# A change to a kernel

A Trainium2 kernel in raw Bass. Each change is traced through the code before it is run; then its result is given, and at the end why.

## The inputs

From the reference program:

~~~python
D_MODEL = 1024
BATCH = 1
SEQ = 256
DEPTH = 2
DN_ALPHA = (2.0 * DEPTH) ** 0.25
DN_BETA = (8.0 * DEPTH) ** -0.25
LN_EPS = 1e-5
NEG_INF = -1e30
D_FF = 256 * ((8 * D_MODEL // 3 + 255) // 256)
MACARON_WEIGHT = 0.5
CONV_CH = D_MODEL
CONV_WIDTH = 31
SSM_D_INNER = D_MODEL
SSM_HEAD_DIM = 64
SSM_HEADS = SSM_D_INNER // SSM_HEAD_DIM
SSM_GROUPS = 4
SSM_HEADS_PER_GROUP = SSM_HEADS // SSM_GROUPS
SSM_STATE = 128
SSM_CONV_WIDTH = 4
SSM_CHUNK = 256
SSM_CONV_DIM = SSM_D_INNER + 2 * SSM_GROUPS * SSM_STATE
NSA_HEAD_DIM = 64
NSA_HEADS = D_MODEL // NSA_HEAD_DIM
NSA_KV_HEADS = 4
NSA_GQA = NSA_HEADS // NSA_KV_HEADS
CMP_LEN = 32
CMP_STRIDE = 16
CMP_HIDDEN = 2 * NSA_HEAD_DIM
SEL_BLOCK = 64
N_SELECT = 16
WINDOW = 512
Q_BLOCK = 64
FORCED_SCORE = 1e4
ROPE_THETA = 10000.0
N_BRANCH = 3
A_IN = 2 * CONV_CH
B_IN = 2 * SSM_D_INNER + 2 * SSM_GROUPS * SSM_STATE + SSM_HEADS
C_IN = NSA_HEADS * NSA_HEAD_DIM + 6 * NSA_KV_HEADS * NSA_HEAD_DIM + 3 * NSA_HEADS
def setup_inputs(seed=0):
    out = dict(first_inputs(seed))
    for name, value in second_inputs(seed + 1).items():
        if name != "x":
            out[name + "_2"] = value
    return out
def setup_inputs(seed=0):
    import zlib
    import numpy as np
    out = dict(_drawn_inputs(seed))
    spreads = {}
    factors = {'ada_b': 8.0,
     'conv_a_b': 8.0,
     'norm_a_g': 8.0,
     'norm_a_b': 8.0,
     'ssm_conv_b': 8.0,
     'ssm_a_log': 2.668,
     'ssm_d': 6.433,
     'ssm_norm_w': 8.0,
     'cmp_pe_k': 8.0,
     'cmp_pe_v': 8.0,
     'cmp_k_w1': 8.0,
     'cmp_k_w2': 8.0,
     'cmp_v_w1': 4.925,
     'cmp_v_w2': 4.173,
     'norm_mix_2': 3.054,
     'att_q_norm_2': 8.0,
     'att_k_norm_2': 8.0,
     'att_sinks_2': 61.792,
     'm_head_norm_2': 7.019}
    for name, (base, spread) in spreads.items():
        noise = np.random.default_rng([zlib.crc32(name.encode()), seed]).standard_normal(out[name].shape)
        drawn = base * np.exp(spread * noise) if base else spread * noise
        out[name] = __import__('jax').numpy.asarray(drawn.astype(out[name].dtype))
    for name, factor in factors.items():
        out[name] = (out[name] * factor).astype(out[name].dtype)
    return out
~~~

## The kernel

This version passes the check below. Parts that the changes do not touch are left out, as marked.

~~~python
from contextlib import ExitStack
import numpy as np
import concourse.bass as bass
from concourse import mybir
F32 = mybir.dt.float32
F32R = mybir.dt.float32r
BF16 = mybir.dt.bfloat16
ALU = mybir.AluOpType
ACT = mybir.ActivationFunctionType
AX = mybir.AxisListType.X
P = 128
S = 256
D = 1024
ND = D // P
DEPTH = 2
RING = 9
HIGH = 3
FF = 2816
NF = FF // P
FF2 = 4096
NF2 = FF2 // P
TAPS_A, TAPS_B = 31, 4
# ... lines 23 to 62 left out
def mix1(i):
    if i < C_CK:
        return i - C_MIX
    if i < C_PA:
        return C_CK - C_MIX + [gate_a(n) for n in (6, 7)].index(i)
    if i < C_ATT:
        return FRONT + [gate_b(n) for n in range(8)].index(i)
    if i >= C_PC:
        return FRONT + 16 + i - C_SPLIT
    return FRONT + 8 + [gate_c(n) for n in range(8)].index(i)
# ... lines 73 to 86 left out
    at, out = 0, {}
# ... lines 88 to 92 left out
PAR1 = offsets([("ada_b", 72), ("ada_next", 16), ("ln_g", 24), ("ln_b", 24), ("aw", ND * TAPS_A), ("ab", 8), ("ag", 8), ("abb", 8),
# ... lines 94 to 96 left out
CON = offsets([("ident", 128), ("mean", 128), ("ones", 128), ("neg", 128), ("tri", 384), ("eps", 1), ("eps2", 1),
# ... lines 98 to 101 left out
def constants():
    f = np.float32
    p = np.arange(P)
    con = np.zeros((P, CON["all"]), f)
# ... lines 106 to 114 left out
    put(con, CON, "eps", np.full((P, 1), 1e-5, f))
# ... lines 116 to 123 left out
    for par in range(2):
# ... lines 125 to 180 left out
SIGNALS1 = dict(
    layer_done=1, par=16, umod=24, uhi=36, ulo=36, hi=6 * NF + MIX1, lo=4 * NF, lo_m=MIX1 - FRONT, lo_g=2 * NF + FRONT,
    aside=16, back=16, whole=24, based=3, pairs=6, silu=2 * NF, hid=2 * NF, hidhi=2 * NF, hidlo=2 * NF, resid=24, mu=4, cent=32,
    sq=40, var=5, sd=5, sg=8, glu=8, copied=23, aconv=8, xconv=16, xsilu=16, kpe=2, rotp=12, rope=12,
# ... lines 185 to 187 left out
SIGNALS2 = dict(
# ... lines 189 to 191 left out
    umod=16, uhi=16, ulo=16, hi=2 * NF2 + MIX2, lo=NF2, lo_g=NF2 + MIX2, vtt=1, vtc=1)
# ... lines 193 to 197 left out
def memory(nc, ctx):
    def sb(name, n, dt=F32):
        return ctx.enter_context(nc.sbuf_tensor(name, [P, n], dt))
    def typed_twice(name, n):
        with nc.sbuf_tensor(name, [P, n], F32) as whole:
# ... lines 203 to 220 left out
    ap_ = sb("ap", ND * (S + TAPS_A - 1))
    ac, acr = typed_twice("ac", ND * S)
# ... lines 223 to 235 left out
    m.con = sb("con", CON["all"])
    m.con_of = lambda name, n=P, at=0: m.con[:, CON[name] + at:CON[name] + at + n]
    m.conb = sb("conb", max(CON1["all"], CON2["all"]))
    m.par = sb("par", PAR1["all"])
# ... lines 240 to 252 left out
    m.sq = tiles(eb[:], ND)
# ... lines 254 to 256 left out
    m.apad = tiles(ap_[:], ND)
# ... lines 258 to 260 left out
    m.ac = tiles(ac[:], ND)
    m.oT = m.ac
# ... lines 263 to 286 left out
    m.sums = small[:, 444:452].rearrange("p (b r) -> p b r", b=2)
# ... lines 288 to 295 left out
    m.sq_a = m.gate_a
# ... lines 297 to 305 left out
    m.sd, m.rs = st[:, 0:256], st[:, 256:512]
# ... lines 307 to 310 left out
    m.qk_raw = [ac[:, i * 256:(i + 1) * 256] for i in range(5)]
# ... lines 312 to 331 left out
    m.ps = ctx.enter_context(nc.psum_tensor("ps", [P, 8, 512], F32))
    return m
def chunk_of(m, i):
    at = ((m.first + i) % RING) * 1024
# ... lines 336 to 339 left out
    at = ((m.first + i) % HIGH) * 1024
    return m.high[:, at:at + 1024]
def low_of(m, i):
    at = ((m.first + i) % RING) * 1024
    return m.low[:, at:at + 1024]
def product3(mm, out, m, i, k, xh, xl, start, stop, cols=(0, P), **kw):
    a, b = k * P + cols[0], k * P + cols[1]
    hi, lo = high_of(m, i)[:, a:b], low_of(m, i)[:, a:b]
    mm(out, hi, xh, start=start, stop=False, **kw)
    mm(out, hi, xl, start=False, stop=False, **kw)
    return mm(out, lo, xh, start=False, stop=stop, **kw)
def two(ps, bank, a=0, n=256):
    return ps[:, bank, a:a + 2 * n].rearrange("p (n t) -> p n t", n=2)
def stream_weights(sp, m, source, stream):
    def load(c, it=0):
        src = source[bass.ds(c + it * RING, 1)].rearrange("a p n -> (a p) n")
        slot = stream.slot(0, c)
        sp.wait_ge(stream.done, stream.done_value(0, c - RING, it))
        sp.dma_start(m.ring[:, slot * 1024:(slot + 1) * 1024], src).then_inc(stream.landed[slot], 16)
# ... lines 359 to 380 left out
def tensor1(nc, t, m, sem, stream, ada):
    ps, con = m.ps, m.con_of
    landed, done = stream.landed, stream.done
    mm = nc.tensor.matmul
    def layer(l):
        m.first = stream.first(l)
        at = lambda name, k: l * SIGNALS1[name] + k
# ... lines 388 to 400 left out
        def accumulate_ones(bank, src, signal, k0, ones):
            for n in range(ND):
                t.wait_ge(sem[signal], at(signal, k0 + n + 1))
                last = mm(ps[:, bank, 0:S], ones, src[:, n], start=n == 0, stop=n == ND - 1)
            return last
        def layer_norm(at, src, sq, mu_bank, var_bank, resid_k):
            accumulate_ones(mu_bank, src, resid_k[0], resid_k[1], con("mean")).then_inc(sem["mu"], 1)
            rms(at[0], sq, var_bank)
        def rms(k, sq, bank):
            accumulate_ones(bank, sq, "sq", 8 * k, con("mean")).then_inc(sem["var"], 1)
        def ffn(q, cb):
            if q == 1:
                t.wait_ge(sem["sd"], at("sd", 4))
            for b in range(4):
                mm(ps[:, b, :], m.zero[:, 0:P], m.zero[:], start=True, stop=False, skip_group_check=True)
            def up(i, f, fk):
                for c in range(2):
                    t.wait_ge(sem["lo"], at("lo", 2 * NF * q + 2 * fk + c + 1))
# ... lines 419 to 422 left out
            def up_first(i):
                t.wait_ge(sem["lo"], at("lo", 2 * NF * q + 2))
# ... lines 425 to 432 left out
                t.wait_ge(sem["lo_g"], at("lo_g", q * (NF + FRONT) + fk + 1))
                t.wait_ge(sem["hidlo"], at("hidlo", q * NF + fk + 1))
                for n in range(ND):
                    x = product3(mm, ps[:, n // 2, (n % 2) * S:(n % 2 + 1) * S], m, i, n, m.hidhi[:, f % 3],
                                 m.hidlo[:, f % 3], start=False, stop=last, skip_group_check=True)
                    if last and n in (1, 3, 5):
                        x.then_inc(sem["pairs"], 1)
                x.then_inc(done, 1)
            up_first(cb)
            with t.Fori(0, 3) as it:
                for j in range(6):
                    up(cb + 2 + 3 * j, 1 + j, 6 * it + 1 + j)
                    if j == 5:
                        column_sums(t, mm, m, ada, ada.summed_group(l, q, it))
                    down(cb + 4 + 3 * j, j, 6 * it + j)
            for f in range(19, NF):
                up(cb + 3 * f - 1, f, f)
                down(cb + 3 * f + 1, f - 1, f - 1)
            down(cb + 65, 21, 21, last=True)
        ffn(0, C_FFN0)
        layer_norm((0,), m.h, m.u, 4, 5, ("resid", 0))
        modulation_rows(t, mm, m, ada, ada.group(l, 1))
        unit = lambda j: 4 + j % 4
        j = 0
        for n in range(8):
            if n >= 4:
                t.wait_ge(sem["glu"], at("glu", n - 3))
            elif n == 3:
                t.wait_ge(sem["sg"], at("sg", 1))
            if n == 0:
                low_made(C_GLU + 1)
                for k in range(ND):
                    t.wait_ge(sem["ulo"], at("ulo", 8 + k + 1))
                    for c in range(2):
                        last = product3(mm, ps[:, unit(3 * c), c * S:(c + 1) * S], m, C_GLU + c, k, m.uhi[:, k], m.ulo[:, k],
                                        start=k == 0, stop=k == ND - 1, skip_group_check=True)
                        if k == ND - 1:
                            last.then_inc(done, 1)
            else:
                project(C_GLU + 2 * n, ps[:, unit(j), 0:S]).then_inc(done, 1)
                project(C_GLU + 2 * n + 1, ps[:, unit(j), S:2 * S]).then_inc(done, 1)
            if n == 2:
                t.wait_ge(ada.rows, l + 1)
                modulation_columns(nc, m).then_inc(ada.mixed, 1)
            j += 1
        for n in range(12):
            if n < 4:
                t.wait_ge(sem["glu"], at("glu", n + 5))
            else:
                t.wait_ge(sem["copied"], at("copied", n - 3))
            project(C_XBC + 2 * n, ps[:, unit(j), 0:S]).then_inc(done, 1)
            project(C_XBC + 2 * n + 1, ps[:, unit(j), S:2 * S]).then_inc(done, 1)
            j += 1
        t.wait_ge(sem["copied"], at("copied", 9))
        project(C_SMALL, ps[:, unit(j), 0:S]).then_inc(done, 1)
        j += 1
        for n in range(8):
            t.wait_ge(sem["copied"], at("copied", 10 + n))
            project(C_Q + 2 * n, ps[:, unit(j), 0:S]).then_inc(done, 1)
# ... lines 492 to 501 stand in the diff
            j += 1
        for n in range(4):
            t.wait_ge(sem["copied"], at("copied", 20 + n))
            for c in range(2):
                last = mm(ps[:, unit(j), c * S:(c + 1) * S], c1("rot"), m.qr[:, 2 * n + c], start=True, stop=True)
            last.then_inc(sem["rotp"], 1)
            j += 1
        for b in range(2):
            if b == 1:
                t.wait_ge(sem["sd"], at("sd", 2))
            t.wait_ge(sem["copied"], at("copied", 22 + b))
            for c in range(2):
                for a in range(2):
                    last = nc.tensor.transpose(ps[:, b, a * S + c * P:a * S + (c + 1) * P],
                                               m.v_t[:, b, c, a * P:(a + 1) * P], con("ident"))
            last.then_inc(sem["vtt"], 1)
        def project_gate_a(n):
            if n == 0:
                t.wait_ge(sem["xconv"], at("xconv", NXB))
                for a in range(2):
                    mm(ps[:, 2, S + 64 * a:S + 64 * a + 64], m.gates_t[:, a * P:(a + 1) * P],
                       m.con[64:128, CON["ident"] + 64:CON["ident"] + 128], start=True, stop=True)
            elif n >= 2:
                t.wait_ge(sem["gcopy"], at("gcopy", n - 1))
            project(gate_a(n), ps[:, 2 + n % 2, 0:S]).then_inc(done, 1)
        for n in range(4):
            project_gate_a(n)
        def out_product(i, out, src):
            t.wait_ge(landed[stream.slot(l, i)], landed_at(i))
            for k in range(ND):
                last = mm(out, chunk_tile(m, i, k), src[:, k], start=k == 0, stop=k == 7)
            last.then_inc(done, 1)
        def project_a(n):
            if n == 0:
                t.wait_ge(sem["gcopy"], at("gcopy", 8))
                t.wait_ge(sem["anorm"], at("anorm", 8))
                for q in range(2):
                    for k in range(8):
                        mm(ps[:, 0, S + 8 * q + k:S + 8 * q + k + 1], m.ada_mixed[q][:, k * P:(k + 1) * P],
                           con("ones", 1), start=True, stop=True)
            out_product(C_PA + n, ps[:, n, 0:S], m.ac)
        for b in range(2):
            for g in range(4):
                t.wait_ge(sem["rope"], at("rope", 4 * b + g + 1))
                src = m.kraw[:, b, g // 2]
                mm(ps[:, unit(j), 0:S], c1("dup", P, (g % 2) * P), src, start=True, stop=True)
                mm(ps[:, unit(j), S:2 * S], c1("rdup", P, (g % 2) * P), src, start=True, stop=True)\
                    .then_inc(sem["rotp"], 1)
                j += 1
                if b == 0 and g == 3:
                    project_gate_a(4)
                elif b == 1 and g == 1:
                    project_gate_a(5)
        t.wait_ge(sem["rope"], at("rope", 9))
        for b in range(2):
            t.wait_ge(sem["kpe"], at("kpe", b + 1))
            for c in range(2):
                i = C_CK + 2 * b + c
                t.wait_ge(landed[stream.slot(l, i)], landed_at(i))
# ... lines 561 to 602 left out
        for h in range(4):
            if h == 0:
                t.wait_ge(sem["kcmp"], at("kcmp", 1))
            elif h == 1:
                t.wait_ge(sem["vbc"], at("vbc", 1))
            elif h == 2:
# ... lines 609 to 627 left out
        for a in range(2):
            t.wait_ge(sem["xdt"], at("xdt", 2 * a + 2))
            for h in range(16):
                lo = 64 * (h % 2)
                o = (h // 2) * 16
                last = mm(ps[:, unit(j + h % 2), o:o + CMP], m.qr[lo:lo + 64, h // 2, a * P:(a + 1) * P],
                          kcmp[lo:lo + 64, h // 4], start=True, stop=True)
# ... lines 635 to 653 left out
        for h in range(16):
# ... lines 655 to 659 left out
            if h < 15:
# ... lines 661 to 665 left out
                elif r == 1:
                    t.wait_ge(sem["cbm"], at("cbm", g + 1))
                elif r == 2:
# ... lines 669 to 683 left out
            elif r == 2:
                t.wait_ge(sem["arg"], at("arg", 4 * g + 2))
                out_product(C_SSM + 3 * g + 1, ps[:, unit(j), 0:S], m.ac)
                j += 1
            elif r == 3:
# ... lines 689 to 706 left out
        def scores(i):
# ... lines 708 to 711 left out
            for r in range(4):
                h = 4 * g + r
                lo = 64 * (h % 2)
                last = mm(score_view(ps, i, a)[:, place_of(r)], m.qr[lo:lo + 64, h // 2, a * P:(a + 1) * P],
                          m.kr[lo:lo + 64, b, g, 0:kl], start=True, stop=True)
# ... lines 717 to 768 left out
        rms(2, m.sq, 0)
# ... lines 770 to 773 left out
        for i in range(16):
# ... lines 775 to 781 left out
            elif i % 2 == 0 and i <= 10:
                t.wait_ge(sem["outm"], at("outm", 8 + i // 2))
                gate_product(2 + i // 2, 1)
            elif i % 2 == 1:
# ... lines 786 to 796 left out
            elif i == 15:
# ... lines 798 to 832 left out
def scalar1(nc, a, m, sem, stream, ada, par_source, aside, con_source, con_b, next_hi):
    ps, con = m.ps, m.con_of
    landed, done = stream.landed, stream.done
    act = nc.scalar.activation
    def layer(l):
        m.first = stream.first(l)
        at = lambda name, k: l * SIGNALS1[name] + k
        landed_at = lambda i, rounds=0: stream.landed_value(l, i, rounds)
        done_at = lambda i, rounds=0: stream.done_value(l, i, rounds)
        par = lambda name, at=0, n=1: m.par[:, PAR1[name] + at:PAR1[name] + at + n]
# ... lines 843 to 850 left out
        def high_u(i, dst):
            for n in range(ND):
                a.wait_ge(sem["umod"], at("umod", 8 * i + n + 1))
                act(dst[:, n], m.u[:, n], ACT.Identity, bias=m.entry[:, 32 * i + 8 + n:32 * i + 9 + n])\
                    .then_inc(sem["uhi"], 1)
        def whole_h(i):
            for n in range(ND):
                a.wait_ge(sem["whole"], at("whole", 8 * i + n + 1))
                last = act(m.h[:, n], m.h[:, n], ACT.Identity, bias=m.entry[:, 32 * i + 24 + n:32 * i + 25 + n])
# ... lines 860 to 893 left out
        def squares(k, src, dst, signal, k0, var_bank, park=False):
            for n in range(ND):
                a.wait_ge(sem[signal], at(signal, k0 + n + 1))
                act(dst[:, n], src[:, n], ACT.Square).then_inc(sem["sq"], 1)
            if park:
                a.dma_start(aside, src).then_inc(sem["aside"], 16)
            a.wait_ge(sem["var"], at("var", k + 1))
            act(m.sd, ps[:, var_bank, 0:S], ACT.Sqrt, bias=con("eps", 1)).then_inc(sem["sd"], 1)
        if l == 0:
            first_highs(C_FFN0)
        ffn(0, C_FFN0)
        squares(0, m.ac, m.u, "cent", 0, 5, park=True)
        high_u(1, m.uhi)
        j = 0
        for n in range(8):
            later_high(C_GLU + 2 * n + 3)
            a.wait_ge(done, done_at(C_GLU + 2 * n + 1))
            if n >= 4:
                a.wait_ge(sem["glu"], at("glu", n - 3))
            act(m.sg[:, n % 4], ps[:, bank(j if n > 0 else 3), S:2 * S], ACT.Sigmoid).then_inc(sem["sg"], 1)
            if n == 0:
                a.wait_ge(ada.used, ND * (ada.group(l, 1) + 1))
                act(m.ada_rows, ps[:, 2, 0:S], ACT.Copy).then_inc(ada.rows, 1)
            later_high(C_GLU + 2 * n + 4)
            j += 1
        copied = sem["copied"]
        for n in range(8):
            later_high(C_XBC + 2 * n + 3)
            a.wait_ge(done, done_at(C_XBC + 2 * n + 1))
            act(m.xpad[:, 2 * n:2 * n + 2, TAPS_B - 1:], two(ps, bank(j)), ACT.Copy).then_inc(copied, 1)
            later_high(C_XBC + 2 * n + 4)
            j += 1
        for n in range(4):
            later_high(C_Z + 2 * n + 3)
            a.wait_ge(done, done_at(C_Z + 2 * n + 1))
            act(m.z[:, 2 * n:2 * n + 2], two(ps, bank(j)), ACT.Silu).then_inc(copied, 1)
            later_high(C_Z + 2 * n + 4)
            j += 1
        a.wait_ge(done, done_at(C_SMALL))
        act(m.gates_t, ps[64:128, bank(j), 0:S], ACT.Sigmoid)
        act(m.dtraw, ps[0:16, bank(j), 0:S], ACT.Identity, bias=par("dtb")[0:16]).then_inc(copied, 1)
        later_high(C_SMALL + 3)
        j += 1
        for n in range(4):
            later_high(C_Q + 2 * n + 3)
            a.wait_ge(done, done_at(C_Q + 2 * n + 1))
            act(m.qr[:, 2 * n:2 * n + 2], two(ps, bank(j)), ACT.Copy, scale=0.125).then_inc(copied, 1)
            later_high(C_Q + 2 * n + 4)
            j += 1
        for b, dst in enumerate((m.kc, m.vc)):
            later_high(C_KC + 2 * b + 3)
            a.wait_ge(done, done_at(C_KC + 2 * b + 1))
            for par_ in range(2):
                for nxt in range(2):
                    last = act(dst[64 * nxt:64 * nxt + 64, par_::2, 0:S - nxt],
                               two(ps[64 * par_:64 * par_ + 64], bank(j))[:, :, nxt:S], ACT.Copy)
            last.then_inc(copied, 1)
            later_high(C_KC + 2 * b + 4)
            j += 1
        act(m.dtw[:, 0], m.dtraw, ACT.Abs)
# ... lines 954 to 971 stand in the diff
            later_high(C_VS + 2 * b + 4)
            j += 1
        for n in range(ND):
            a.wait_ge(sem["anrs"], at("anrs", n + 1))
            act(m.ac[:, n], m.ac[:, n], ACT.Silu, scale=par("ag", n), bias=par("abb", n)).then_inc(sem["anorm"], 1)
        for b in range(2):
            a.wait_ge(sem["vtt"], at("vtt", b + 1))
            act(m.vt[:, b], two(ps, b), ACT.Copy)
        def high_after(i, before):
            a.wait_ge(landed[stream.slot(l, i)], landed_at(i))
            a.wait_ge(done, done_at(before))
            high(i)
        def keep_gate_a(n):
            a.wait_ge(done, done_at(gate_a(n)))
            if n == 0:
                act(m.gates, ps[:, 2, S:S + P].rearrange("p (a c) -> p a c", a=2)[:, :, 0:48], ACT.Copy)
            act(m.gate_a[:, n], ps[:, 2 + n % 2, 0:S], ACT.Copy).then_inc(sem["gcopy"], 1)
        for n in range(NXB):
            if n % 2 == 0 and n < 12:
                keep_gate_a(n // 2)
                if n < 6:
                    high_after(gate_a(n // 2 + 3), gate_a(n // 2))
                elif n >= 8:
                    high_after(gate_a(n // 2 + 2), gate_a(n // 2))
            a.wait_ge(sem["xconv"], at("xconv", n + 1))
            act(m.xc[:, n], m.xc[:, n], ACT.Silu).then_inc(sem["xsilu"], 1)
        j += 12
        a.wait_ge(done, done_at(C_CV + 1))
        act(m.gk, ps[:, bank(j), 0:60], ACT.Gelu_apprx_tanh)
        for r in range(4):
            last = act(m.gr[:, :, r, 0:CMP], ps[:, bank(j), 64:124].rearrange("p (g n) -> p g n", g=4),
                       ACT.Gelu_apprx_tanh)
        last.then_inc(sem["gelu"], 1)
        j += 1
        keep_gate_a(6)
        a.wait_ge(sem["kc1"], at("kc1", 1))
        act(m.kcr, ps[:, bank(j), 0:60], ACT.Copy).then_inc(sem["kcr"], 1)
        j += 3
        keep_gate_a(7)
        a.drain()
        act(m.gate_a[:], m.gate_a[:], ACT.Sigmoid).then_inc(sem["outsg"], 1)
        j += 4
        for n in range(2):
            high_after(gate_b(n), gate_a(7))
        j += 1
        a.wait_ge(sem["acs"], at("acs", 1))
        act(m.nacs, ps[:, bank(j), 0:32], ACT.Copy, scale=-1.0)
        act(m.ident_r, m.con[0:16, CON["ident"]:CON["ident"] + 16], ACT.Copy)
        act(m.decay_hi, ps[0:16, bank(j), S:2 * S], ACT.Copy).then_inc(sem["acsc"], 1)
        j += 5
        s_unit = j + 4
        def decayed(h):
            a.wait_ge(sem["arg"], at("arg", h + 1))
            act(m.ee[:, h % 2], m.ee[:, h % 2], ACT.Exp).then_inc(sem["ee"], 1)
        def square_y(n0, n1):
            for n in range(n0, n1):
                a.wait_ge(sem["ysil"], at("ysil", n + 1))
                act(m.sq[:, n], m.yb[:, n], ACT.Square).then_inc(sem["sq"], 1)
        decayed(0)
        for h in range(16):
# ... lines 1032 to 1039 left out
            if h % 2 == 1:
# ... lines 1041 to 1046 left out
                elif n == 6:
# ... lines 1048 to 1059 left out
        a.wait_ge(sem["var"], at("var", 3))
        act(m.sd, ps[:, 0, 0:S], ACT.Sqrt, bias=con("eps", 1)).then_inc(sem["sd"], 1)
        def exps(i):
# ... lines 1063 to 1066 left out
            for r in range(4):
                last = act(m.e[:, i % 2, r, 0:P * (k + 1)], score_view(ps, i, k)[:, r], ACT.Exp,
                           bias=m.nmx[:, i % 2, r:r + 1], accum_out=m.sums[:, i % 2, r:r + 1])
# ... lines 1070 to 1084 left out
        def keep_gate(n, bank_):
            a.wait_ge(done, done_at(gate_c(n)))
            act(m.gate_c[:, n], ps[:, bank_, 0:S], ACT.Copy).then_inc(sem["gcopy"], 1)
# ... lines 1088 to 1091 left out
        for i in range(16):
            if i + 1 < 16:
                exps(i + 1)
            if i % 2 == 0 and i <= 10:
# ... lines 1096 to 1099 left out
                elif n == 7:
                    a.dma_start(m.h, aside).then_inc(sem["back"], 16)
# ... lines 1102 to 1120 left out
        squares(3, m.h, m.u, "cent", 16, 1)
# ... lines 1122 to 1124 left out
            a.dma_start(m.par[:], par_source[l + 1]).then_inc(sem["par"], 16)
        squares(4, m.h, m.u, "cent", 24, 5)
    a.dma_start(m.par[:], par_source[0]).then_inc(sem["par"], 16)
# ... lines 1128 to 1149 left out
def affine(nc, v, m, i, g, b):
    tt, ts = nc.vector.tensor_tensor, nc.vector.tensor_scalar
    e = lambda k: m.entry[:, 32 * i + 8 * k:32 * i + 8 * k + 8]
    sc1 = m.sc1[:, 8 * i:8 * i + 8]
    ts(sc1, m.mod[:, 24 * i + 8:24 * i + 16], 1.0, None, ALU.add)
    ts(e(2), g, ALPHA, None, ALU.mult)
    ts(e(3), b, ALPHA, None, ALU.mult)
# ... lines 1157 to 1162 left out
def vector1(nc, v, m, sem, stream, ada, squared):
    ps, con = m.ps, m.con_of
    landed, done = stream.landed, stream.done
    tt, ts, stt = nc.vector.tensor_tensor, nc.vector.tensor_scalar, nc.vector.scalar_tensor_tensor
    def layer(l):
        m.first = stream.first(l)
        at = lambda name, k: l * SIGNALS1[name] + k
        landed_at = lambda i, rounds=0: stream.landed_value(l, i, rounds)
        done_at = lambda i, rounds=0: stream.done_value(l, i, rounds)
        par = lambda name, at=0, n=1: m.par[:, PAR1[name] + at:PAR1[name] + at + n]
# ... lines 1173 to 1175 left out
        def low(i, count):
            v.wait_ge(sem["hi"], at("hi", count))
            tt(low_of(m, i), chunk_of(m, i), high_of(m, i), ALU.subtract).then_inc(sem["lo"], 1)
        def half_gate(i):
            g = m.mod[:, (3 * i + 2) * 8:(3 * i + 3) * 8]
            ts(g, g, 0.5, None, ALU.mult)
# ... lines 1182 to 1184 left out
        def enter(i, src):
            for n in range(ND):
                stt(m.u[:, n], src[:, n], m.entry[:, 32 * i + n:32 * i + n + 1], m.rs_h[:], ALU.mult, ALU.mult)\
# ... lines 1188 to 1191 left out
        def low_of_u(i, n):
            v.wait_ge(sem["uhi"], at("uhi", (0, 8, 28)[i] + n + 1))
            hi = (m.uhi if i == 1 else m.uhi_ffn)[:, n]
            stt(m.ulo[:, n], m.u[:, n], m.entry[:, 32 * i + 8 + n:32 * i + 9 + n], hi, ALU.add, ALU.subtract)\
                .then_inc(sem["ulo"], 1)
        def whole_h(i):
            for n in range(ND):
                stt(m.h[:, n], m.h[:, n], m.entry[:, 32 * i + 16 + n:32 * i + 17 + n], m.rs_h[:], ALU.mult, ALU.mult)\
                    .then_inc(sem["whole"], 1)
        def residual(k0, i, place, ready, lows):
            v.wait_ge(sem["based"], at("based", i + 1))
            for n in range(ND):
                ready(n)
                lows(n)
                stt(m.h[:, n], place(n), gate(i, n), m.h[:, n], ALU.mult, ALU.add).then_inc(sem["resid"], 1)
        def centre(k, src, bank_, k0, dst=None):
            v.wait_ge(sem["mu"], at("mu", k + 1))
            for n in range(ND):
                tt((src if dst is None else dst)[:, n], src[:, n], ps[:, bank_, 0:S], ALU.subtract).then_inc(sem["cent"], 1)
        def inverse_root(k, rs=m.rs):
            v.wait_ge(sem["sd"], at("sd", k + 1))
            nc.vector.reciprocal(rs, m.sd)
            v.drain()
        def norm(at, bank_, dst=None):
            centre(at[0], m.h, bank_, 0, dst)
# ... lines 1217 to 1222 left out
        def ffn(q, cb, keep, next_low):
# ... lines 1224 to 1253 left out
                low(cb + 3 * f + 3, HIGHS * q + 3 * f + 4)
                hidden_low(f, f)
                if f == 19:
                    low(cb + 3 * f + 5, HIGHS * q + 3 * f + 6)
            keep()
            hidden(21, 21)
            hidden_low(21, 21)
            def ready(n):
                if n in (0, 2, 4):
                    v.wait_ge(sem["pairs"], at("pairs", 3 * q + n // 2 + 1))
                elif n == 6:
                    v.wait_ge(done, done_at(cb + 65))
            def lows(n):
                if n == 0:
                    next_low(0)
                    next_low(1)
            residual(16 * q, 2 * q, lambda n: ps[:, n // 2, (n % 2) * S:(n % 2 + 1) * S], ready, lows)
            next_low(2)
        def keep_first():
            v.wait_ge(sem["par"], at("par", 16))
            tt(m.mod[:, 16:40], m.raw[:], par("ada_b", 16, 24), ALU.add)
            v.drain()
            half_gate(0)
            affine(nc, v, m, 1, par("ln_g", 0, 8), par("ln_b", 0, 8))
        def keep_mixed():
            v.wait_ge(ada.mixed, l + 1)
            tt(m.mod[:, 40:48].rearrange("p (j a) -> p j a", a=2),
               ps[:, 3, 0:S].rearrange("p (a j r) -> p j a r", a=2, j=4)[:, :, :, 0],
               par("ada_b", 40, 8).rearrange("p (j a) -> p j a", a=2), ALU.add)
            v.drain()
        def mix_group(it, k, bank_):
            g = ada.group(l, 1, it)
            tile = (m.ada, m.ada_late)[it - 1][k]
            sums = ps[:, bank_:bank_ + 2, :]
            wide = lambda t: t.rearrange("p (b n) -> p b n", b=2)
            c = m.cvec[:, k:k + 1]
            v.wait_ge(ada.landed[k], 16 * (g + 1))
            if k == 0:
                last = ts(sums, wide(tile), c, None, ALU.mult)
            else:
                last = stt(sums if k < ND - 1 else wide(m.ada_mixed[it - 1]), wide(tile), c, sums, ALU.mult, ALU.add)
            last.then_inc(ada.used, 1)
        def keep_last():
            tt(m.mod[:, 64:72], m.raw[:, 0:8], par("ada_b", 64, 8), ALU.add)
            tt(m.mod[:, 0:16], m.raw[:, 8:24], par("ada_next", 0, 16), ALU.add)
            nc.vector.tensor_copy(m.ln_last[:, 0:8], par("ln_g", 16, 8))
            nc.vector.tensor_copy(m.ln_last[:, 8:16], par("ln_b", 16, 8))
            v.drain()
            v.nop().then_inc(sem["layer_done"], 1)
            half_gate(2)
            affine(nc, v, m, 0, m.ln_last[:, 0:8], m.ln_last[:, 8:16])
        if l == 0:
            for c in range(HIGH):
                first_low(0, c)
        ffn(0, C_FFN0, keep_first, lambda c: None)
        norm((0, 0), 4, m.ac)
        enter(1, m.ac)
        nc.vector.memset(m.apad[:, :, 0:TAPS_A - 1], 0.0)
        nc.vector.memset(m.xpad[:, :, 0:TAPS_B - 1], 0.0)
# ... lines 1313 to 1322 stand in the diff
                    if k == 0:
                        ts(sums(n), src[:, n, 0:S], par(w, n * taps), par(b, n), ALU.mult, ALU.add)
                    elif k < taps - 1:
                        stt(sums(n), src[:, n, k:k + S], par(w, n * taps + k), sums(n), ALU.mult, ALU.add)
# ... lines 1327 to 1346 stand in the diff
            if n == 4:
                centre(1, m.ac, 0, 8)
        inverse_root(1)
        for n in range(ND):
            tt(m.ac[:, n], m.ac[:, n], m.rs, ALU.mult).then_inc(sem["anrs"], 1)
        j = 31
        def both(t, n=2, k=S):
            return t.rearrange("p (a t) -> p a t", a=1).to_broadcast([P, n, k])
        cos, sin = c1("cos", S), c1("sin", S)
        for n in range(4):
            v.wait_ge(sem["rotp"], at("rotp", n + 1))
            q, tmp = m.qr[:, 2 * n:2 * n + 2], m.sg[:, 2 * (n % 2):2 * (n % 2) + 2]
            tt(tmp, two(ps, bank(j)), both(sin), ALU.mult)
            tt(q, q, both(cos), ALU.mult)
            v.drain()
            tt(q, q, tmp, ALU.add).then_inc(sem["rope"], 1)
            j += 1
        for n in range(8):
            v.wait_ge(sem["rotp"], at("rotp", 5 + n))
            k, tmp = m.kr[:, n // 4, n % 4], m.sg[:, n % 4]
            tt(tmp, ps[:, bank(j), S:2 * S], sin, ALU.mult)
            tt(k, ps[:, bank(j), 0:S], cos, ALU.mult)
            v.drain()
            tt(k, k, tmp, ALU.add).then_inc(sem["rope"], 1)
            j += 1
        j += 2
        v.wait_ge(sem["dtexp"], at("dtexp", 1))
        log1p(nc, v, m.dtw[:, 1], m.dtw[:, 0], m.dtw[:, 2], m.dtw[:, 3], m.dtw[:, 4])
        ts(m.dtw[:, 0], m.dtraw, 0.0, None, ALU.max)
        v.drain()
        tt(m.dtw[:, 3], m.dtw[:, 3], m.dtw[:, 0], ALU.add)
        v.drain()
        ts(m.dtw[:, 4], m.dtw[:, 3], m.aexp[0:16], -1.0, ALU.mult, ALU.mult).then_inc(sem["dtv"], 1)
        v.drain()
        v.wait_ge(sem["kc2"], at("kc2", 1))
        g4 = lambda t: t.rearrange("p (g n) -> p g n", g=4)
        ends = lambda t: both(t[:, 31:S:16], 4, CMP)
        tmp = m.sg[:, 0, 0:60]
        tt(g4(tmp), g4(ps[:, bank(j), 0:60]), ends(sin), ALU.mult)
        tt(g4(m.kcmp), g4(m.kcr), ends(cos), ALU.mult)
        v.drain()
        tt(m.kcmp, m.kcmp, tmp, ALU.add).then_inc(sem["kcmp"], 1)
        j += 1
        v.wait_ge(sem["vb"], at("vb", 1))
        for r in range(4):
            last = nc.vector.tensor_copy(m.vb[32 * r:32 * r + 32, :, r // 2, (r % 2) * 64:(r % 2) * 64 + 64],
                                         ps[32 * r:32 * r + 32, bank(j), 0:256].rearrange("p (g d) -> p g d", g=4))
        last.then_inc(sem["vbc"], 1)
        j += 1
        def add_branch(branch, n, y, chunk):
            g = (m.gate_b, m.gate_c)[branch - 1][:, n]
            if n == 0:
                v.wait_ge(sem["outsg"], at("outsg", 1 + branch))
            v.wait_ge(done, done_at(chunk))
            tt(g, y, g, ALU.mult)
            v.drain()
            tt(m.merged[:, n], m.merged[:, n], g, ALU.add).then_inc(sem["outm"], 1)
        def first_branch(n, chunk, b):
            v.wait_ge(done, done_at(chunk))
# ... lines 1406 to 1442 left out
        def exponent(h):
# ... lines 1444 to 1446 left out
            ts(m.ee[:, h % 2, 0:S], ps[:, b, 0:S], m.nacs[:, h:h + 1], 0.0, ALU.add, ALU.min)
            ts(m.ee[:, h % 2, S:S + P], ps[:, b, P:S], m.nacs[:, 16 + h:17 + h], 0.0, ALU.add, ALU.min)\
                .then_inc(sem["arg"], 1)
        def skip_and_gate(n0, n1):
            for n in range(n0, n1):
                v.wait_ge(sem["yh"], at("yh", 4 * (n // 2) + 4))
                stt(m.yb[:, n], m.xc[:, n], par("dsk", n), ps[:, n // 2, (n % 2) * S:(n % 2 + 1) * S], ALU.mult, ALU.add)
# ... lines 1454 to 1464 left out
        def compressed_factors():
# ... lines 1466 to 1475 left out
            ts(m.cst[:, 1, 0], m.cst[:, 1, 0], con("valid", 1), None, ALU.mult)
# ... lines 1477 to 1483 left out
        for h in range(16):
# ... lines 1485 to 1498 left out
            elif h == 3:
                affine(nc, v, m, 2, par("ln_g", 8, 8), par("ln_b", 8, 8))
            elif h == 4:
                compressed_factors()
            elif h == 6:
# ... lines 1504 to 1508 left out
            elif h == 14:
# ... lines 1510 to 1521 left out
        def weights(i):
# ... lines 1523 to 1525 left out
            nc.vector.reciprocal(f, m.sums[:, i % 2])
# ... lines 1527 to 1531 left out
            for r in range(4):
                p = m.e[:, i % 2, r, 0:P * (a + 1)]
                last = ts(p, p, f[:, r:r + 1], None, ALU.mult)
# ... lines 1535 to 1545 left out
        for n in range(ND):
            stt(m.yb[:, n], m.yb[:, n], par("nw", n), m.rs, ALU.mult, ALU.mult).then_inc(sem["bnorm"], 1)
        for i in range(16):
# ... lines 1549 to 1553 left out
            elif i in (1, 3, 5, 7):
# ... lines 1555 to 1574 left out
        def lows(n):
            if n in range(1, 6):
                low_mix(C_SPLIT + 6 + n)
            elif n == 6:
# ... lines 1579 to 1589 left out
    v.wait_ge(sem["par"], 16)
# ... lines 1591 to 1595 left out
    for n in range(ND):
        stt(m.h[:, n], m.h[:, n], m.ln_last[:, n:n + 1], m.rs_h[:], ALU.mult, ALU.mult).then_inc(sem["whole"], 1)
    for n in range(ND):
        v.wait_ge(squared, n + 1)
        ts(m.h[:, n], m.h[:, n], m.ln_last[:, 8 + n:9 + n], None, ALU.add)
def gpsimd1(nc, g, m, sem, stream, ada, ada_source):
# ... lines 1602 to 1612 left out
    def layer(l):
        m.first = stream.first(l)
        at = lambda name, k: l * SIGNALS1[name] + k
# ... lines 1616 to 1648 left out
        late = {20: 0, 22: 1, 24: 2, 26: 3, 27: 4, 29: 5, 35: 6, 37: 7}
        for n, i in enumerate(range(C_MIX, C_CK)):
# ... lines 1651 to 1654 left out
            elif n in late:
                load_late(late[n])
        g.wait_ge(ada.used, (third + 1) * ND)
        for b, (src, pe) in enumerate(((m.kc, "pek"), (m.vc, "pev"))):
            g.wait_ge(sem["copied"], at("copied", 18 + b))
            for q in range(16):
                last = nc.gpsimd.tensor_scalar(m.kp[b][:, q].rearrange("p (g n) -> p g n", g=4), src[:, :, 2 * q:2 * q + 225:16],
# ... lines 1662 to 1669 left out
def log1p(nc, v, y, z, z2, out, p):
    tt, ts, stt = nc.vector.tensor_tensor, nc.vector.tensor_scalar, nc.vector.scalar_tensor_tensor
    ts(z, y, 2.0, None, ALU.add)
# ... lines 1673 to 1679 left out
    ts(p, z2, 1.0 / 15, None, ALU.mult)
    v.drain()
    for c in (13, 11, 9, 7, 5, 3):
        stt(p, p, 1.0 / c, z2, ALU.add, ALU.mult)
        v.drain()
    stt(out, p, 1.0, z, ALU.add, ALU.mult)
    v.drain()
    ts(out, out, 2.0, None, ALU.mult)
    v.drain()
def tensor2(nc, t, m, sem, stream, pairs, con_b):
    ps, con = m.ps, m.con_of
    landed, done = stream.landed, stream.done
    mm = nc.tensor.matmul
    def layer(l):
        m.first = stream.first(l)
        at = lambda name, k: at2(l, name, k)
# ... lines 1696 to 1704 left out
        def rms(k):
            for n in range(ND):
                t.wait_ge(sem["usq"], at("usq", 8 * k + n + 1))
                last = mm(ps[:, 0, 0:S], con("mean"), m.sq[:, n], start=n == 0, stop=n == ND - 1)
            last.then_inc(sem["uvar"], 1)
        rms(0)
# ... lines 1711 to 1771 left out
        for n in range(5):
            if n == 0:
                t.wait_ge(sem["hsd"], at("hsd", 5))
            elif n < 4:
# ... lines 1776 to 1794 left out
        def scores(i):
# ... lines 1796 to 1798 left out
            for r in range(4):
                lo = 64 * (r % 2)
                last = mm(score_view(ps, i, a)[:, place_of(r)], m.qa[lo:lo + 64, 2 * g + r // 2, a * P:(a + 1) * P],
                          m.ka[lo:lo + 64, g, 0:P * (a + 1)], start=True, stop=True)
# ... lines 1803 to 1847 left out
        def scale_side(h):
            lo = 64 * (h % 2)
# ... lines 1850 to 1853 left out
            q, k = m.qm[lo:lo + 64, h // 2], m.km[lo:lo + 64, h // 2]
# ... lines 1855 to 1873 left out
        def square_sums():
            t.wait_ge(sem["scaled"], at("scaled", 4))
            for h in range(4):
                last = mm(ps[0:4, 3, S:2 * S], c2("sel", 4, 4 * h), m.sq[:, h], start=h == 0, stop=h == 3)
# ... lines 1878 to 1884 left out
        def branch(k4):
# ... lines 1886 to 1888 left out
            elif k4 in (1, 3):
# ... lines 1890 to 1934 left out
        rms(1)
# ... lines 1936 to 1938 left out
        def up(i, f, fk):
            t.wait_ge(sem["lo"], at("lo", fk + 1))
# ... lines 1941 to 1953 left out
        t.wait_ge(sem["lo"], at("lo", 1))
# ... lines 1955 to 1969 left out
def scalar2(nc, a, m, sem, stream, whole):
    ps, con = m.ps, m.con_of
    landed, done = stream.landed, stream.done
    act = nc.scalar.activation
    def layer(l):
        m.first = stream.first(l)
        at = lambda name, k: at2(l, name, k)
        landed_at = lambda i, rounds=0: stream.landed_value(l, i, rounds)
        done_at = lambda i, rounds=0: stream.done_value(l, i, rounds)
        par = lambda name, at=0, n=1: m.par2[:, l * PAR2["all"] + PAR2[name] + at:l * PAR2["all"] + PAR2[name] + at + n]
# ... lines 1980 to 1986 left out
        def rms(k):
            for n in range(ND):
                if k == 0 and l == 0:
                    a.wait_ge(whole, DEPTH * SIGNALS1["whole"] + n + 1)
                    act(m.sq[:, n], m.h[:, n], ACT.Square, bias=m.ln_last[:, 8 + n:9 + n]).then_inc(sem["usq"], 1)
                    continue
                if n % 2 == 0:
                    a.wait_ge(sem["xres"], at("xres", n // 2 + 1 if k == 1 else n // 2 - 3))
                act(m.sq[:, n], m.h[:, n], ACT.Square).then_inc(sem["usq"], 1)
            a.wait_ge(sem["uvar"], at("uvar", k + 1))
            act(m.sd, ps[:, 0, 0:S], ACT.Sqrt, bias=con("eps2", 1)).then_inc(sem["usd"], 1)
        def high_u(i, dst):
            for n in range(ND):
                a.wait_ge(sem["umod"], at("umod", 8 * i + n + 1))
                act(dst[:, n], m.u[:, n], ACT.Copy).then_inc(sem["uhi"], 1)
        rms(0)
# ... lines 2003 to 2005 left out
        def queries(q, first, banks):
# ... lines 2007 to 2009 left out
            for c, b in enumerate(banks):
                src = ps[:, b, c * S:(c + 1) * S]
                act(m.qk_raw[q + c], src, ACT.Copy)
                last = act(m.hsq[q + c], src, ACT.Square)
# ... lines 2014 to 2017 left out
        act(m.ow[:, 0], ps[0:4, bank(1), 0:S], ACT.Identity, bias=par("ib")[0:4])
        act(m.ow[:, 1], ps[32:36, bank(1), 0:S], ACT.Identity, bias=par("fb")[32:36]).then_inc(copied, 1)
# ... lines 2020 to 2036 left out
        def root(n, j):
            a.wait_ge(sem["hvar"], at("hvar", n + 1))
            act(m.hsq[n], ps[:, bank(j), 0:S], ACT.Sqrt, bias=con("eps2", 1)).then_inc(sem["hsd"], 1)
        def pair_copy(i, dst, b):
            later_high(i + 3)
            a.wait_ge(done, done_at(i + 1))
            act(dst, two(ps, b), ACT.Copy).then_inc(copied, 1)
# ... lines 2044 to 2064 left out
        def gate_copy(k, bank_):
# ... lines 2066 to 2068 left out
            act(m.gate2[:, 2 * k:2 * k + 2], two(ps, bank_), ACT.Copy).then_inc(sem["gcopy"], 1)
# ... lines 2070 to 2074 left out
        def exps(i):
# ... lines 2076 to 2078 left out
            for r in range(4):
                act(m.e[:, i % 2, r, 0:P * (i % 2 + 1)], score_view(ps, i, i % 2)[:, r], ACT.Exp,
                    bias=m.nmx[:, i % 2, r:r + 1], accum_out=m.sums[:, i % 2, r:r + 1])
# ... lines 2082 to 2105 left out
        def square_head(h):
            a.wait_ge(sem["num"], at("num", h + 1))
            act(m.sq[:, h], ps[:, h, 0:S], ACT.Square).then_inc(sem["hsq"], 1)
        j = 0
        for h in range(4):
# ... lines 2111 to 2117 left out
            elif h < 3:
# ... lines 2119 to 2126 left out
        act(m.ow[:, 1], m.ow[:, 1], ACT.Sqrt, bias=m.con[0:4, CON["eps2"]:CON["eps2"] + 1]).then_inc(sem["hsd"], 1)
# ... lines 2128 to 2130 left out
        rms(1)
# ... lines 2132 to 2158 left out
def vector2(nc, v, m, sem, stream, pairs, con_b):
    ps, con = m.ps, m.con_of
    landed, done = stream.landed, stream.done
    tt, ts, stt = nc.vector.tensor_tensor, nc.vector.tensor_scalar, nc.vector.scalar_tensor_tensor
    def layer(l):
        m.first = stream.first(l)
        at = lambda name, k: at2(l, name, k)
        landed_at = lambda i, rounds=0: stream.landed_value(l, i, rounds)
        done_at = lambda i, rounds=0: stream.done_value(l, i, rounds)
        par = lambda name, at=0, n=1: m.par2[:, l * PAR2["all"] + PAR2[name] + at:l * PAR2["all"] + PAR2[name] + at + n]
        c2 = lambda name, n=P, at=0: m.conb[:, CON2[name] + at:CON2[name] + at + n]
        bank = lambda j: 4 + j % 4
        def rms(k, gain, uhi):
            v.wait_ge(sem["usd"], at("usd", k + 1))
            nc.vector.reciprocal(m.rs, m.sd)
            v.drain()
            for n in range(ND):
                stt(m.u[:, n], m.h[:, n], par(gain, n), m.rs, ALU.mult, ALU.mult).then_inc(sem["umod"], 1)
                if n >= 1:
                    low_u(k, n - 1, uhi)
            low_u(k, ND - 1, uhi)
# ... lines 2180 to 2182 left out
        rms(0, "nmix", m.uhi2)
# ... lines 2184 to 2186 left out
        ts(w(1), w(1), 0.0, None, ALU.min)
# ... lines 2188 to 2196 left out
        ts(w(5), w(4), -1.0, None, ALU.mult)
        v.drain()
        tt(w(6), w(5), w(2), ALU.subtract).then_inc(sem["mt"], 1)
        for n in range(5):
# ... lines 2201 to 2203 left out
            stt(m.qk_raw[n], m.qk_raw[n], par("qn" if n < 4 else "kn"), m.hsq[n], ALU.mult, ALU.mult)\
# ... lines 2205 to 2208 left out
        for n in range(5):
            b = bank(15 + n)
            dst = m.qa[:, n] if n < 4 else m.kda
            v.wait_ge(sem["rotp"], at("rotp", n + 1))
            tt(m.tmp[n % 2], ps[:, b, 0:S], c2("sinq" if n < 4 else "sink", S), ALU.mult)
            tt(dst, m.qk_raw[n], c2("cosq" if n < 4 else "cosk", S), ALU.mult)
            v.drain()
            tt(dst, dst, m.tmp[n % 2], ALU.add).then_inc(sem["rope"], 1)
# ... lines 2217 to 2219 left out
        def maxima(i):
# ... lines 2221 to 2233 left out
            ts(m.nmx[:, i % 2], mx, -1.0, None, ALU.mult)
# ... lines 2235 to 2237 left out
        def weights(i):
            f = m.fac[:, i % 2]
            v.wait_ge(sem["ex"], at("ex", i + 1))
            tt(f, m.sums[:, i % 2], m.esink[:, i % 2], ALU.add)
# ... lines 2242 to 2244 left out
            for r in range(4):
                p = m.e[:, i % 2, r, 0:P * (i % 2 + 1)]
                last = ts(p, p, f[:, r:r + 1], None, ALU.mult)
# ... lines 2248 to 2254 left out
        def scaled(h):
            v.wait_ge(sem["hsq"], at("hsq", h + 1))
            stt(m.hm[:, h], ps[:, h, 0:S], par("hn", h), m.om[:, h], ALU.mult, ALU.mult).then_inc(sem["scaled"], 1)
        for h in range(4):
# ... lines 2259 to 2262 left out
            ts(m.ee[:, h % 2, 0:S], ps[:, b, 0:S], m.rt[:, 0, h:h + 1], 0.0, ALU.add, ALU.min)
            ts(m.ee[:, h % 2, S:S + P], ps[:, b, P:S], m.rt[:, 1, h:h + 1], 0.0, ALU.add, ALU.min)\
# ... lines 2265 to 2278 left out
        stt(factor, ps[0:4, 3, S:2 * S], 1.0 / P, recip, ALU.mult, ALU.mult)
# ... lines 2280 to 2304 left out
        def low(i, count):
            v.wait_ge(sem["hi"], at("hi", MIX2 + count))
            tt(low_of(m, i), chunk_of(m, i), high_of(m, i), ALU.subtract).then_inc(sem["lo"], 1)
# ... lines 2308 to 2314 left out
        rms(1, "nffn", m.uhi_ffn)
# ... lines 2316 to 2344 left out
        at = lambda name, k: at2(l, name, k)
# ... lines 2346 to 2362 left out
def build(nc, x, c, con, con1, con2, stream1, ada_w, stream2, par1, par2, aside, out):
    with ExitStack() as ctx:
        m = memory(nc, ctx)
        sem = lambda name: ctx.enter_context(nc.semaphore(name))
# ... lines 2367 to 2395 left out
        def _(a):
            a.wait_ge(inputs, 80)
            nc.scalar.activation(m.cvec[:, 0:8], m.cvec[:, 8:16], ACT.Silu).then_inc(silu_c, 1)
            scalar1(nc, a, m, sem1, first, ada, par1, aside, con2, con_b, sem2["hi"])
# ... lines 2400 to 2435 left out
def pack1(i):
    streams, pars = [], []
    for l in range(DEPTH):
# ... lines 2439 to 2469 left out
        put("aw", i["conv_a_w"][l].reshape(TAPS_A, ND, P).transpose(2, 1, 0).reshape(P, -1))
        put("ab", columns(i["conv_a_b"][l]))
# ... lines 2472 to 2479 left out
        for name, src in (("pek", "cmp_pe_k"), ("pev", "cmp_pe_v")):
            put(name, i[src][l].reshape(16, P).T)
# ... lines 2482 to 2525 left out
def kernel(**inputs):
# ... lines 2527 to 2529 left out
    con, con1, con2 = constants()
# ... lines 2531 to 2541 left out
    aside = nc.dram_tensor("h_aside", (P, ND, S), F32, kind="Internal").ap()
    build(nc, *args, aside, out)
    got = run_bass_kernel_spmd(nc, [{k + "_dram": a for k, a in arrays.items()}], core_ids=[0]).results[0]["out_t"]
    return np.ascontiguousarray(np.asarray(got).transpose(2, 1, 0)).reshape(1, S, D)
~~~

## The check

Each version is built for the chip and then run in the instruction-level simulator with its race detector on. The run must end, and the outputs must be finite and agree with the reference within bounds. A version can fail by a data race, a semaphore race, a deadlock, NaN or inf, wrong values, a read of memory that it has not written, or a refusal by the build. The simulator fills memory that was never written with NaN and refuses most reads of bytes that still belong to an earlier tile.

## Change 1, to the kernel above

~~~diff
--- before.py
+++ after.py
@@ -492,10 +492,11 @@
             project(C_Q + 2 * n + 1, ps[:, unit(j), S:2 * S]).then_inc(done, 1)
             j += 1
             if n == 6:
-                t.wait_ge(sem["aconv"], at("aconv", 5))
+                t.wait_ge(sem["aconv"], at("aconv", 6))
                 accumulate_ones(0, m.ac, "aconv", 0, con("mean")).then_inc(sem["mu"], 1)
-        rms(1, m.sq_a, 1)
         for b in range(2):
+            if b == 1:
+                rms(1, m.sq_a, 1)
             t.wait_ge(sem["copied"], at("copied", 18 + b))
             for c in range(2):
                 project(C_VS + 2 * b + c, ps[:, unit(j), c * S:(c + 1) * S]).then_inc(done, 1)
@@ -954,18 +955,19 @@
         act(m.aexp[0:16], par("alog")[0:16], ACT.Exp)
         a.drain()
         act(m.dtw[:, 1], m.dtw[:, 0], ACT.Exp, scale=-1.0).then_inc(sem["dtexp"], 1)
-        for n in range(ND):
-            a.wait_ge(sem["cent"], at("cent", 8 + n + 1))
-            act(m.sq_a[:, n], m.ac[:, n], ACT.Square).then_inc(sem["sq"], 1)
         for b in range(2):
             later_high(C_KS + 2 * b + 3)
             a.wait_ge(done, done_at(C_KS + 2 * b + 1))
             act(m.kraw[:, b], two(ps, bank(j)), ACT.Copy).then_inc(copied, 1)
             later_high(C_KS + 2 * b + 4)
             j += 1
-        a.wait_ge(sem["var"], at("var", 2))
-        act(m.sd, ps[:, 1, 0:S], ACT.Sqrt, bias=con("eps", 1)).then_inc(sem["sd"], 1)
+        for n in range(ND):
+            a.wait_ge(sem["cent"], at("cent", 8 + n + 1))
+            act(m.sq_a[:, n], m.ac[:, n], ACT.Square).then_inc(sem["sq"], 1)
         for b in range(2):
+            if b == 1:
+                a.wait_ge(sem["var"], at("var", 2))
+                act(m.sd, ps[:, 1, 0:S], ACT.Sqrt, bias=con("eps", 1)).then_inc(sem["sd"], 1)
             later_high(C_VS + 2 * b + 3)
             a.wait_ge(done, done_at(C_VS + 2 * b + 1))
             act(m.v_t[:, b], two(ps, bank(j)), ACT.Copy).then_inc(copied, 1)
@@ -1313,10 +1315,9 @@
         def glu(n):
             v.wait_ge(sem["sg"], at("sg", n + 1))
             tt(m.apad[:, n, TAPS_A - 1:], ps[:, bank(n), 0:S], m.sg[:, n % 4], ALU.mult).then_inc(sem["glu"], 1)
-        for n in range(4):
+        for n in range(2):
             glu(n)
-        keep_mixed()
-        def conv(dst, src, w, b, taps, lo, bank_, signal, beside=lambda k: None):
+        def conv(dst, src, w, b, taps, lo, bank_, signal):
             sums = lambda n: ps[:, bank_ + (n - lo) // 2, (n - lo) % 2 * S:(n - lo) % 2 * S + S]
             for k in range(taps):
                 for n in range(lo, lo + 4):
@@ -1327,20 +1328,37 @@
                     else:
                         stt(dst[:, n], src[:, n, k:k + S], par(w, n * taps + k), sums(n), ALU.mult, ALU.add)\
                             .then_inc(sem[signal], 1)
-                beside(k)
                 v.drain()
-        v.wait_ge(sem["aside"], at("aside", 16))
-        def beside_first(k):
-            if k in (3, 5, 7, 9):
-                glu(4 + (k - 3) // 2)
-            elif k >= 12 and k % 2 == 0 and k < 28:
-                mix_group(1, (k - 12) // 2, 2)
-        late = (2, 4, 6, 8, 10, 12, 16, 20)
-        def beside_second(k):
-            if k in late:
-                mix_group(2, late.index(k), 0)
-        conv(m.ac, m.apad, "aw", "ab", TAPS_A, 0, 0, "aconv", beside_first)
-        conv(m.ac, m.apad, "aw", "ab", TAPS_A, 4, 2, "aconv", beside_second)
+        starts = (0, 0, 14, 14, 31, 31, 45, 45)
+        late = (47, 49, 51, 53, 55, 57, 61, 65)
+        def beside(r):
+            if r in (6, 13):
+                glu(2 + r // 13)
+                if r == 13:
+                    keep_mixed()
+                    v.wait_ge(sem["aside"], at("aside", 16))
+            if r in (17, 20, 24, 28):
+                glu(4 + (17, 20, 24, 28).index(r))
+            if r in range(26, 42, 2):
+                mix_group(1, (r - 26) // 2, 2)
+            elif r in late:
+                mix_group(2, late.index(r), 2)
+        def tap(n, k):
+            sums = ps[:, n // 2 % 2, n % 2 * S:n % 2 * S + S]
+            x, w = m.apad[:, n, k:k + S], par("aw", n * TAPS_A + k)
+            if k == 0:
+                ts(sums, x, w, par("ab", n), ALU.mult, ALU.add)
+            elif k < TAPS_A - 1:
+                stt(sums, x, w, sums, ALU.mult, ALU.add)
+            else:
+                stt(m.ac[:, n], x, w, sums, ALU.mult, ALU.add).then_inc(sem["aconv"], 1)
+        v.drain()
+        for r in range(starts[-1] + TAPS_A):
+            for n in range(ND):
+                if 0 <= r - starts[n] < TAPS_A:
+                    tap(n, r - starts[n])
+            beside(r)
+            v.drain()
         for n in (0, 4, 8, 12):
             v.wait_ge(sem["copied"], at("copied", n // 2 + 2))
             conv(m.xc, m.xpad, "xw", "xb", TAPS_B, n, 2, "xconv")
~~~

### Trace

1. Hunks in order.
- Tensor queue: the wait before the mean in PSUM bank 0 goes from `aconv` 5 to 6. `rms(1, m.sq_a, 1)` (bank 1, `sq`, `var`) moves between the C_VS projections b=0 and b=1.
- Scalar queue: the eight squares of `m.ac` into `m.sq_a` move behind the two `kraw` copies. The `var` wait and the root into `m.sd` move between the `v_t` copies.
- Vector queue: `glu(0)` and `glu(1)` come first, and the other glu calls go inside the rounds. `keep_mixed` and the `aside` wait go to round 13. Taps run with staggered starts in banks 0 and 1. Both mix groups use banks 2 and 3.

2. Rounds by hand. `starts = (0, 0, 14, 14, 31, 31, 45, 45)` and 31 taps give: tiles 0,1 rounds 0–30; tiles 2,3 rounds 14–44; tiles 4,5 rounds 31–61; tiles 6,7 rounds 45–75. `range(starts[-1] + TAPS_A)` is 76 rounds, ending at 75. Every tile gets all its taps.

3. Sums places. `ps[:, n // 2 % 2, n % 2 * S:...]` puts tiles 0,1,4,5 in bank 0 and 2,3,6,7 in bank 1. Does tile 4 overwrite tile 0 too soon? Tile 0's last read is round 30, tile 4's first write is round 31, with `v.drain()` between. Likewise tile 2 ends at 44 and tile 6 starts at 45. Each tap reads the sum its predecessor wrote one round earlier, also past a drain. The Trainium skill's VectorE page says a same-engine read after write needs more than queue order; the per-round drain supplies it here.

4. Inputs of the taps. `glu(n)` writes `m.apad[:, n]`. Calls 0 and 1 precede the added drain; 2 at r=6 and 3 at r=13 precede tiles 2,3 at round 14; 4 to 7 at r=17, 20, 24, 28 precede 31 and 45. The left pads are written by the memset before the first drain. All inputs are written and drained.

5. Does delaying glu close a cycle? Tensor's n=4 waits glu 1, n=5 glu 2, n=6 glu 3, n=7 glu 4. Glu 1 and 2 come before round 0; glu 3 comes at r=6 and needs sg 3, which the scalar makes after C_GLU+5 with no glu wait. `keep_mixed` at r=13 waits `ada.mixed`, which tensor raises at n=2, after `ada.rows`, itself raised by the scalar at its n=0. Then `glu(4)` at r=17 needs sg 5; scalar n=4 waits glu 1, and tensor n=4 likewise. Sigmoid n=7 waits glu 4, given at r=13, before the r=28 call. No cycle among these.

6. `aside` wait. `squares(..., park=True)` sends `m.ac` out by DMA. The first new write into `m.ac` is at round 30, while the wait stands at r=13. The parking read is over.

7. `keep_mixed` reads bank 3, and the scalar reads bank 2 for the rows. Could a mix group destroy these? `mix_group(1, 0, 2)` starts at r=26, after `keep_mixed` at 13, and `ada.mixed` follows `ada.rows`. Closed by that order. Taps in bank 0 now start before `ada.mixed`: the scalar takes the rows from bank 2 and the vector takes the columns from bank 3. The bodies of `modulation_rows` and `modulation_columns` are left out; no printed use of banks 0 and 1 occurs there.

8. Mix groups. `range(26, 42, 2)` gives eight calls at 26–40, k=0..7; `late` gives eight at 47–65. Group 1's last read of its sums is r=40, group 2 overwrites at 47. Consecutive k are at least one drained round apart. `conv(m.xc, ..., 2, "xconv")` takes banks 2 and 3 only after round 75. The order of `ada.used` increments is kept. The bodies of the late loads are left out. Their printed places are indices 20 to 37 of the mix chunks; tensor's Q loop begins after GLU's 16 chunks, 24 chunks of x and z and the small one, so index 37 comes before the block at `n == 6`.

9. Mean in bank 0. aconv rises to 2 at round 30, 4 at 44, 6 at 61, 8 at 75. At `at("aconv", 6)` tiles 4,5 have finished with bank 0, while tiles 6,7 stay in bank 1. `accumulate_ones` waits up to 8 before the last products. With the old value 5, tile 5 might still be reading bank 0; 6 is the value needed. No bank conflict.

10. `rms(1)` in bank 1 waits `sq` 9 to 16. Each square waits `cent`, `cent` follows `mu` 2, and that follows aconv 8, so the vector has left bank 1. `rms(1)` is safe against the taps.

11. Does moving `rms` deadlock? Tensor: C_KS, then C_VS b=0, then rms. Scalar: `kraw` b=0 and b=1 need C_KS done, then the squares. Highs for C_VS and C_VS+1 come from `later_high(C_KS + 4)` and `(C_KS + 5)`, ahead of the squares. Then `v_t[0]` needs C_VS+1 done, which precedes rms on tensor. Scalar waits `var` 2 only after that, and tensor's rms needs only `sq` 16. Tensor b=0 waits copied 18 (kc), before the moved block. Vector's `centre(1, ...)` comes after two xconv groups needing copied 4. No cycle.

12. Bank 0 again: the transposes for b=0 wait copied 22, raised by `v_t[0]`, which now stands after all eight squares and so after cent 16. The vector's reads of the mean are over. For b=1, `sd` 2 is awaited before bank 1 is written. Both orders stand.

13. `m.sd`: the root is written once `var` 2 is met, and `inverse_root(1)` waits sd 2. The sq, var, sd and copied increments each keep one issuing queue and their sequence, so no count meets a wrong increment.

14. Moved writes. `kraw[0]` is now copied without waiting for `cent`, so possibly while vector still taps `apad`; `v_t[0]` is now written while tensor may read `sq_a`. Do these share bytes? The definitions of `kraw` and `v_t` are left out. Printed views give `sq_a` as `gate_a` and `apad` as a buffer of its own. The old order already let `kraw` be written beside live `sq_a`; overlap with `apad`, or of `v_t` with `sq_a`, is not shown. This stays the open risk.

15. Operands: taps are VectorE with one PSUM input in fp32 and scalars from `m.par`; `mix_group` only changes its bank number. The removed `beside` parameter has no remaining caller, since the xconv call passes none. The build has nothing new to refuse.

16. Weighing: rounds, banks, counts and waits all close on printed lines. The riskiest new access is the mean's write to bank 0 beside running taps, closed by `t.wait_ge(sem["aconv"], at("aconv", 6))`. The remaining doubt is aliasing of the earlier `kraw` and `v_t` copies, which would show as a data race. The forecast is a pass.

Verdict before the run: it passes the check (chance of passing: 69 in 100).

### Result

The version passed the check. It also gave the right result on a Trainium2 chip.

## Why change 1 passed

A near version failed with a data race:

~~~text
RaceCondition: Single-core race (core 0)
READ(ap) without proper synchronization with prior op WRITE(ap) which is DVE instruction #224, but this READ is only synchronized with DVE instructions through #223.
Prior Instruction I-18677 : DVE Memset out=[dt.float32@ap_set:[[2288, 128], [286, 8], [1, 30]]] mode=Const constant=0 
[cut]
~~~

From that version to this one:

~~~diff
--- before.py
+++ after.py
@@ -1353,4 +1353,5 @@
             else:
                 stt(m.ac[:, n], x, w, sums, ALU.mult, ALU.add).then_inc(sem["aconv"], 1)
+        v.drain()
         for r in range(starts[-1] + TAPS_A):
             for n in range(ND):
~~~

The easiest place to break is round 0. `tap(0, 0)` reads `m.apad[:, n, k:k + S]`: columns 0 to 29 come from `nc.vector.memset(m.apad[:, :, 0:TAPS_A - 1], 0.0)`, the rest from `glu(0)`.

Before the change, `keep_mixed()` stood between those writes and the first conv tap, and its `v.drain()` also fenced them. The change moves `keep_mixed()` to round 13, so that fence goes. The added `v.drain()` ahead of `for r in range(starts[-1] + TAPS_A)` replaces it, and the drain ending each round covers the later `glu` writes.

The near version differs only by that drain. Its message names the prior write, a DVE Memset on `ap_set` with `[286, 8], [1, 30]`: eight tiles, 30 pad columns, the `m.apad` memset. The read of `ap` was synchronized only through #223, while the memset is #224. The reader is not named. Every printed tap after round 0 stands past a round's drain, so among the printed reads only a tap of round 0 fits.

The deciding rule, from the message, is that a read needs synchronization with the earlier DVE write of the same bytes. The Trainium skill's VectorE page agrees that the engine's own pipeline flush does not make a same-engine read after write safe. It also reports that one intervening DVE op removed the staleness it measured; the `xpad` memset and two `glu` calls lie between here. The near version's behaviour on a chip is not run.

The trace in hindsight. The forecast was right. Step 4 decided it: glu 0 and 1 "precede the added drain" and the pads are written "before the first drain". That is the very place where the near version failed. The trace did not note that the move of `keep_mixed` took away the earlier fence, and step 16 ranked the bank 0 mean as riskier.

No step misreads the code, but step 16 overstates when it says that rounds, banks, counts and waits "all close on printed lines", because steps 7 and 8 lean on bodies that are left out. Recounted: 76 rounds, tiles 4 and 5 at rounds 31 to 61, `aconv` 6 at round 61, `copied` 22 for the first `v_t`.

Steps 7, 8 and 14 rested on left-out lines: the modulation bodies, the late loads and the `kraw` and `v_t` definitions. For the simulated run, the pass settles step 14's aliasing doubt and the load order in step 8: no race and no hang was reported.

To carry over. When a helper that ends in a drain is moved later on the VectorE queue, check which earlier writes, memsets included, that drain also fenced for the reads left behind, and that another drain, or a wait that covers those writes, still stands between.
